# A change to a kernel

A Trainium2 kernel in Tile for eight cores. Each change is traced through the code before it is run; then its result is given, and at the end why.

## The inputs

From the reference program:

~~~python
D_MODEL = 4096
BATCH = 1
SEQ = 256
DEPTH = 1
D_MIX = D_MODEL
D_GLA = D_MIX // 2
D_S5 = D_MIX - D_GLA
GLA_HEADS = 4
GLA_DK_TOTAL = D_GLA // 2
GLA_DK = GLA_DK_TOTAL // GLA_HEADS
GLA_DV = D_GLA // GLA_HEADS
GLA_GATE_RANK = 16
GLA_GATE_TAU = 16.0
GLA_CHUNK = 64
S5_GROUP = 16
S5_GROUPS = D_S5 // S5_GROUP
S5_STATE = 64
S5_DT_MIN = 1e-3
S5_DT_MAX = 1e-1
DEEPNORM_ALPHA = (2.0 * DEPTH) ** 0.25
DEEPNORM_BETA = (8.0 * DEPTH) ** -0.25
NORM_EPS = 1e-5
SPLIT_IDX = (
    GLA_DK_TOTAL,
    2 * GLA_DK_TOTAL,
    2 * GLA_DK_TOTAL + D_GLA,
    2 * GLA_DK_TOTAL + D_GLA + GLA_GATE_RANK,
    2 * GLA_DK_TOTAL + 2 * D_GLA + GLA_GATE_RANK,
    2 * GLA_DK_TOTAL + 2 * D_GLA + GLA_GATE_RANK + D_S5,
)
D_IN = 2 * GLA_DK_TOTAL + 2 * D_GLA + GLA_GATE_RANK + 2 * D_S5
kernel_name = 'hymba_gla_s5_deepnorm_adaln'
_first_inputs = setup_float32
_narrow_inputs = setup_float32
~~~

The reference program's inputs, by name, type and shape, before any split over the cores:

~~~text
x: bfloat16 [1, 256, 4096]
c: bfloat16 [1, 4096]
w_ada: bfloat16 [1, 4096, 12288]
b_ada: bfloat16 [1, 12288]
w_in: bfloat16 [1, 4096, 10256]
w_gla_gate: bfloat16 [1, 16, 1024]
b_gla_gate: bfloat16 [1, 1024]
gla_norm_g: bfloat16 [1, 512]
s5_lambda_re: bfloat16 [1, 128, 64]
s5_lambda_im: bfloat16 [1, 128, 64]
s5_log_dt: bfloat16 [1, 128]
s5_b_re: bfloat16 [1, 128, 64, 16]
s5_b_im: bfloat16 [1, 128, 64, 16]
s5_c_re: bfloat16 [1, 128, 16, 64]
s5_c_im: bfloat16 [1, 128, 16, 64]
s5_d: bfloat16 [1, 2048]
w_glu: bfloat16 [1, 2048, 2048]
b_glu: bfloat16 [1, 2048]
w_out: bfloat16 [1, 4096, 4096]
ln_g: bfloat16 [1, 4096]
ln_b: bfloat16 [1, 4096]
~~~

## The kernel

This version passes the check below.

~~~python
import math
from concourse import mybir
import concourse.bass as bass
from concourse.libnrt import PhysicalAddress, get_dma_mask_from_physical
from concourse.replica_groups import logical_to_physical_core_id
BF = mybir.dt.bfloat16
F32 = mybir.dt.float32
ALU = mybir.AluOpType
ACT = mybir.ActivationFunctionType
ALL8 = ("core_a", "core_b", "hbm")
HEAD = ("core_a", "core_b")
ALPHA = 2.0 ** 0.25
EPS = 1e-5
TWO_PI = 2.0 * math.pi
C1 = 6.28125
C2 = TWO_PI - C1
MAGIC = 12582912.0
DEPTH = 3
def input_shard_spec():
    return {
        "x": (None, None, ALL8),
        "w_out": (None, None, ALL8),
        "w_glu": (None, None, ALL8),
        "b_glu": (None, ALL8),
        "ln_g": (None, ALL8),
        "ln_b": (None, ALL8),
        "s5_lambda_re": (None, ALL8, None),
        "s5_lambda_im": (None, ALL8, None),
        "s5_log_dt": (None, ALL8),
        "s5_b_re": (None, ALL8, None, None),
        "s5_b_im": (None, ALL8, None, None),
        "s5_c_re": (None, ALL8, None, None),
        "s5_c_im": (None, ALL8, None, None),
        "s5_d": (None, ALL8),
        "w_gla_gate": (None, None, HEAD),
        "b_gla_gate": (None, HEAD),
        "gla_norm_g": (None, "hbm"),
    }
def kernel(tc, ins, outs):
    nc = tc.nc
    V, S, G, PE, SP = nc.vector, nc.scalar, nc.gpsimd, nc.tensor, nc.sync
    out = outs[0]
    from contextlib import ExitStack
    ET = mybir.EngineType
    with ExitStack() as es:
        sb = es.enter_context(tc.sbuf_pool(name="sb", bufs=1))
        wp = es.enter_context(tc.sbuf_pool(name="wp", bufs=14))
        ps = es.enter_context(tc.psum_pool(name="ps", bufs=1))
        pscr = es.enter_context(tc.psum_pool(name="pscr", bufs=2))
        def T(shape, dt, name):
            return sb.tile(shape, dt, name=name)
        def bank(tag, dt=F32):
            n = 512 if dt == F32 else 1024
            return ps.tile([128, n], dt, name="pb_" + tag, tag=tag)
        def scr(dt=F32):
            n = 512 if dt == F32 else 1024
            return pscr.tile([128, n], dt, name="scr_" + ("f" if dt == F32 else "b"), tag="scr")
        xT_all = T([128, 8, 1088], BF, "xT_all")
        modA = [T([128, 8, 2], F32, f"modA{j}") for j in range(4)]
        qk2 = T([128, 2, 512], BF, "qk2")
        y_all = T([128, 8, 2, 256], BF, "y_all")
        ss_all = T([128, 8, 2], F32, "ss_all")
        st_all = [T([128, 8, 12], F32, f"st_all{t}") for t in range(2)]
        shared = [xT_all, *modA, qk2, y_all, ss_all, *st_all]
        xTf = xT_all[:]
        og_all = xTf[:, :, 0:512]
        os_all = xTf[:, :, 512:1024]
        og_v = og_all.rearrange("p r (a b) -> p r a b", a=2)
        os_v = os_all.rearrange("p r (a b) -> p r a b", a=2)
        yf = y_all[:].rearrange("p r a b -> p r (a b)")
        fin = [yf, og_all]
        NG = 4 + 10
        cc = es.enter_context(tc.collective(replica_groups=[list(range(8))],
                                            shared_outs=[t[:] for t in shared], sems=NG))
        sems = iter(cc.sems)
        es.enter_context(tc.manual_schedule(engines={ET.PE, ET.DVE, ET.Activation, ET.SP, ET.Pool}))
        def share(dst, src_ap):
            sem = next(sems)
            return sem, cc.remote_dma_broadcast_einops(dst, src_ap, remote_sem=sem, repeat="R p f -> S p R f"), dst
        def arrive(sem, inc, dst):
            cc.wait_inc(sem, inc, acquire=[dst])
        def gather(dst, src_ap, also=()):
            sem = next(sems)
            inc = cc.remote_dma_broadcast_einops(dst, src_ap, remote_sem=sem, repeat="R p f -> S p R f")
            cc.wait_inc(sem, inc, acquire=[dst, *also])
        def send(dst, src, sem, arm, to):
            node = arm.node_id_4
            dp = logical_to_physical_core_id(arm.logical - arm.logical % 8 + to, node)
            mask = get_dma_mask_from_physical(arm.pa.phys, dp)
            pa = PhysicalAddress.from_phys(dp)
            cc.remote_dma(dst, src, remote_sem=sem, pid=pa.pnc, routing_id=arm.pa.rid, dma_engine_mask=mask)
        def incoming(arm, frm):
            node = arm.node_id_4
            sp = logical_to_physical_core_id(arm.logical - arm.logical % 8 + frm, node)
            return get_dma_mask_from_physical(sp, arm.pa.phys).bit_count()
        def send_to_0(dst, src):
            sem = next(sems)
            for arm in tc.SwitchCoreId([ET.Pool], n=512):
                send(dst[:, arm.logical % 8, :], src, sem, arm, 0)
            return sem
        def arrive_at_0(pairs):
            for arm in tc.SwitchCoreId([ET.Pool], n=512):
                if arm.logical % 8 == 0:
                    for sem, dst in pairs:
                        cc.wait_inc(sem, sum(incoming(arm, q) for q in range(8)), acquire=[dst])
        loads = []
        def ld(o, i, depth=DEPTH):
            ld1(o, i, depth)
        def ld1(o, i, depth=DEPTH):
            bi = SP.dma_start(out=o, in_=i)
            if len(loads) >= depth:
                tc.add_manual_dep(bi.ins, loads[-depth].ins.name,
                                  mybir.DependencyInfo(mybir.DependencyClass.Sync, mybir.DependencyReason.DATA),
                                  reason="throttle")
            loads.append(bi)
            return bi
        ones_f = T([128, 128], F32, "ones_f")
        V.memset(ones_f[:], 1.0)
        ident_f = T([128, 128], F32, "ident_f")
        G.affine_select(out=ident_f[:], in_=ones_f[:], pattern=[[-1, 128]], compare_op=ALU.is_equal, fill=0.0,
                        base=0, channel_multiplier=1)
        ident = T([128, 128], BF, "ident")
        V.tensor_copy(ident[:], ident_f[:])
        ones_m = T([128, 128], BF, "ones_m")
        V.memset(ones_m[:], 1.0)
        ones_b = T([128, 1], BF, "ones_b")
        V.memset(ones_b[:], 1.0)
        w_ada, w_in, b_ada = ins["w_ada"], ins["w_in"], ins["b_ada"]
        ada_rows = w_ada[0].rearrange("(p k) n -> p k n", p=128)
        def load_ada(j, q):
            off = (pid // 4) * 4096 + (pid % 4) * 256 + 1024 * j
            t = wp.tile([128, 8, 256], BF, name="w")
            ld(t[:], ada_rows[:, 8 * q:8 * q + 8, bass.ds(off, 256)])
            return t
        def load_win(j, off, n, depth=DEPTH):
            t = wp.tile([128, 8, 256], BF, name="w")
            ld(t[:], w_in[0, 1024 * j:1024 * j + 1024, bass.ds(off, n)].rearrange("(k p) n -> p k n", p=128), depth)
            return t
        xN = T([128, 2, 512], BF, "xN")
        SP.dma_start(out=xN[:], in_=ins["x"][0].rearrange("(t p) d -> p t d", p=128))
        c_t = T([128, 32], BF, "c_t")
        SP.dma_start(out=c_t[:], in_=ins["c"][0].rearrange("(p k) -> p k", p=128))
        def load_glu(q):
            t = wp.tile([128, 8, 256], BF, name="w")
            ld(t[:], ins["w_glu"][0, 1024 * q:1024 * q + 1024, :].rearrange("(k p) n -> p k n", p=128))
            return t
        pid = SP.partition_id()
        OQK = (pid % 2) * 1024 + (pid // 2) * 256
        OV = 2048 + pid * 256
        OZG = 4112 + pid * 256
        OU = 4112 + 2048 + pid * 256
        OZS = 4112 + 4096 + pid * 256
        xTo = T([128, 1088], BF, "xTo")
        warm = T([128, 2], F32, "warm")
        S.activation(warm[:, 0:1], ones_f[:, 0:1], ACT.Tanh)
        prm = T([8, 3, 128], BF, "prm")
        ldt8 = T([8, 2], BF, "ldt8")
        b_t = T([128, 2, 8, 16], BF, "b_t")
        cn = T([128, 2, 2, 64], BF, "cn")
        bad = T([1, 4, 256], BF, "bad")
        ada_w = {0: [load_ada(0, 0)]}
        S.dma_start(out=prm[:, 0, :], in_=ins["s5_lambda_re"][0].rearrange("(j e) p -> j (e p)", e=2))
        S.dma_start(out=prm[:, 1, :], in_=ins["s5_lambda_im"][0].rearrange("(j e) p -> j (e p)", e=2))
        S.dma_start(out=ldt8[:], in_=ins["s5_log_dt"][0].rearrange("(j e) -> j e", e=2))
        ada_w[0].append(load_ada(0, 1))
        SP.dma_start(out=xTo[:, 1024:1088].rearrange("p (a n) -> p a n", a=4),
                     in_=w_in[0, bass.ds(pid * 512, 512), 4096:4112].rearrange("(a p) n -> p a n", p=128))
        S.dma_start(out=cn[:, 0], in_=ins["s5_c_re"][0].rearrange("(f g) h p -> (g h) f p", f=2))
        S.dma_start(out=cn[:, 1], in_=ins["s5_c_im"][0].rearrange("(f g) h p -> (g h) f p", f=2))
        ada_w[0].append(load_ada(0, 2))
        bsrc = b_ada[0].rearrange("(g j r n) -> g j r n", j=4, r=4, n=256)
        SP.dma_start(out=bad[:], in_=bsrc[bass.ds(pid // 4, 1), :, bass.ds(pid % 4, 1), :].rearrange("g j r n -> g j (r n)"))
        ada_w[0].append(load_ada(0, 3))
        win = {0: [load_win(0, OU, 256, 2)]}
        ada_w[1] = [load_ada(1, q) for q in range(2)]
        SP.dma_start(out=b_t[:, 0], in_=ins["s5_b_re"][0].rearrange("(j e) p h -> (e p) j h", e=2))
        SP.dma_start(out=b_t[:, 1], in_=ins["s5_b_im"][0].rearrange("(j e) p h -> (e p) j h", e=2))
        win[0].append(load_win(0, OQK, 256))
        col = T([128, 4, 2], BF, "col")
        for n, nm in enumerate(("s5_d", "b_glu", "b_gla_gate", "gla_norm_g")):
            SP.dma_start(out=col[:, n, :], in_=ins[nm][0].rearrange("(f q) -> q f", f=2))
        ada_w[1] += [load_ada(1, q) for q in range(2, 4)]
        win[0] += [load_win(0, o, 256) for o in (OV, OZG, OZS)]
        nvec = T([128, 32], F32, "nvec")
        G.iota(nvec[:], [[1, 32]], base=0, channel_multiplier=0, allow_small_or_imprecise_dtypes=True)
        s5o = {}
        for nm, shape in (("CA", [128, 2, 8, 9, 32]), ("KT", [128, 2, 8, 128])):
            s5o[nm] = T(shape, BF, nm)
            G.memset(s5o[nm][:], 0.0)
        wgg = T([128, 256], BF, "wgg")
        G.memset(wgg[:], 0.0)
        glT = T([128, 256], BF, "glT")
        G.memset(glT[:], 0.0)
        s5o["W"] = T([128, 2, 2, 8, 128], BF, "W")
        scz = T([128, 32, 32], BF, "scz")
        V.memset(scz[:], 0.0)
        mhalf = T([128, 8], F32, "mhalf")
        V.memset(mhalf[:], -0.5)
        m4 = T([128, 4], F32, "m4")
        V.memset(m4[:], 0.0)
        for j4 in range(4):
            V.memset(m4[32 * j4:32 * j4 + 32, j4:j4 + 1], 1.0)
        seg = T([128, 8, 64], F32, "seg")
        V.memset(seg[:], 1.0)
        V.memset(seg[:, :, 0:1], 0.0)
        def silu_parts(dst, z, tmp):
            S.activation(tmp, z, ACT.Tanh, scale=0.5)
            V.scalar_tensor_tensor(dst, tmp, 1.0, z, ALU.add, ALU.mult)
        ct = T([128, 32], F32, "ct")
        S.activation(ct[:], c_t[:], ACT.Tanh, scale=0.5)
        pt = scr(BF)
        ptv = pt[:].rearrange("p (a b) -> p a b", a=4)
        for i in range(4):
            for t in range(2):
                PE.transpose(ptv[:, i, 128 * t:128 * t + 128], xN[:, t, 128 * i:128 * i + 128], ident[:])
        V.tensor_copy(xTo[:, 0:1024], pt[:])
        sx = share(xTf, xTo[:])
        cf = T([128, 32], F32, "cf")
        V.tensor_scalar(cf[:], c_t[:], 0.5, None, ALU.mult)
        sc = T([128, 32], BF, "sc")
        V.scalar_tensor_tensor(sc[:], ct[:], 1.0, cf[:], ALU.add, ALU.mult)
        V.tensor_copy(scz[:, :, 0:1], sc[:].unsqueeze(2))
        hT = T([128, 32, 256], BF, "hT")
        xTv = [xT_all[:, kt // 4, 256 * (kt % 4):256 * (kt % 4) + 256] for kt in range(32)]
        gw = [xT_all[:, kt // 4, 1024 + 16 * (kt % 4):1040 + 16 * (kt % 4)] for kt in range(32)]
        prep_cm = tc.sbuf_pool(name="prep", bufs=1)
        prep_pool = prep_cm.__enter__()
        prep = s5_prep(tc, nc, T, prep_pool, scr, dict(prm=prm, ldt8=ldt8, b_t=b_t, cn=cn, ident=ident, ident_f=ident_f,
                                                       nvec=nvec, col=col, out=s5o))
        def step(n=1):
            for _ in range(n):
                next(prep, None)
        p_g = bank("b3")
        p_u = bank("b0")
        def warm_pe(n):
            for _ in range(n):
                PE.matmul(p_u[:], ones_m[:], xTo[:, 0:512], start=True, stop=True)
        def mod_out(j, pm):
            for ctile in range(2):
                PE.matmul(pm[:, ctile:ctile + 1], bad[:, j, 128 * ctile:128 * ctile + 128], ones_b[0:1, 0:1],
                          start=False, stop=True, skip_group_check=True)
            ms = T([128, 2], F32, f"ms{j}")
            S.copy(ms[:], pm)
            sm = share(modA[j][:], ms[:])
            if j == 0:
                arrive(*sx)
            arrive(*sm)
        def gemv0():
            pm = p_g[:, 256:258]
            for q in range(4):
                for k in range(8):
                    for ctile in range(2):
                        PE.matmul(pm[:, ctile:ctile + 1], ada_w[0][q][:, k, 128 * ctile:128 * ctile + 128],
                                  sc[:, 8 * q + k:8 * q + k + 1], start=(q == 0 and k == 0 and ctile == 0),
                                  stop=False, skip_group_check=True)
            mod_out(0, pm)
        rows = {}
        def gemv(j, qs):
            if 0 in qs:
                rows[j] = scr()
            for q in qs:
                for k in range(8):
                    i = 32 * (k % 4)
                    PE.matmul(rows[j][i:i + 32, 0:256], scz[:, 8 * q + k, :], ada_w[j][q][:, k, :],
                              start=(q == 0 and k < 4), stop=(q == 3 and k >= 4), skip_group_check=True,
                              tile_position=(0, i))
            if 3 in qs:
                rs = prep_pool.tile([128, 256], F32, name="mrow")
                S.copy(rs[:], rows[j][:, 0:256])
                rows[j] = rs
        def gemv_out(j):
            pm = p_g[:, 256 + 2 * j:258 + 2 * j]
            for ctile in range(2):
                PE.matmul(pm[:, ctile:ctile + 1], rows[j][:, 128 * ctile:128 * ctile + 128], ones_f[:, 0:1],
                          start=False, stop=False, skip_group_check=True)
            mod_out(j, pm)
        def make_h(j):
            s1 = T([128, 8], F32, f"s1_{j}")
            V.tensor_scalar(s1[:], modA[j][:, 4:8, :].rearrange("p r c -> p (r c)"), 1.0, None, ALU.add)
            sh = modA[j][:, 0:4, :].rearrange("p r c -> p (r c)")
            for i in range(8):
                kt = 8 * j + i
                if i % 2 == 1:
                    S.activation(hT[:, kt, :], xTv[kt], ACT.Identity, scale=s1[:, i:i + 1], bias=sh[:, i:i + 1])
                else:
                    V.tensor_scalar(hT[:, kt, :], xTv[kt], s1[:, i:i + 1], sh[:, i:i + 1], ALU.mult, ALU.add)
        p_qk = bank("b1")
        p_v = bank("b2")
        p_zg = bank("b4")
        p_zs = bank("b5")
        def acc_T(pb, w, j, ks=range(8)):
            pv = pb[:].rearrange("p (a b) -> p a b", a=2)
            for k in ks:
                kt = 8 * j + k
                for f in range(2):
                    PE.matmul(pv[:, f, :], w[:, k, 128 * f:128 * f + 128], hT[:, kt, :],
                              start=(kt == 0 and f == 0), stop=(kt == 31), skip_group_check=True)
        def acc_v(w, j, ks=range(8)):
            for k in ks:
                kt = 8 * j + k
                for t in range(2):
                    PE.matmul(p_v[:, 256 * t:256 * t + 256], hT[:, kt, 128 * t:128 * t + 128], w[:, k, :],
                              start=(kt == 0 and t == 0), stop=(kt == 31), skip_group_check=True)
        def acc_g(j):
            for kt in range(8 * j, 8 * j + 8):
                i = 32 * (kt % 4)
                PE.matmul(p_g[i:i + 16, 0:256], gw[kt], hT[:, kt, :], start=False, stop=(kt >= 28),
                          skip_group_check=True, tile_position=(0, i))
        step(2)
        gemv0()
        warm_pe(16)
        step(3)
        warm_pe(8)
        make_h(0)
        step(1)
        for i in range(4):
            SP.dma_start(out=wgg[32 * i:32 * i + 16, :], in_=ins["w_gla_gate"][0])
        win[1] = [load_win(1, OU, 256)]
        ada_w[2] = [load_ada(2, q) for q in range(2)]
        win[1].append(load_win(1, OQK, 256))
        ada_w[2] += [load_ada(2, q) for q in range(2, 4)]
        win[1] += [load_win(1, o, 256) for o in (OV, OZG, OZS)]
        badg = T([1, 512], BF, "badg")
        SP.dma_start(out=badg[:], in_=b_ada[0:1, bass.ds(pid * 512 + 8192, 512)])
        win[2] = [load_win(2, OU, 256)]
        ada_w[3] = [load_ada(3, q) for q in range(2)]
        win[2].append(load_win(2, OQK, 256))
        ada_w[3] += [load_ada(3, q) for q in range(2, 4)]
        win[2] += [load_win(2, o, 256) for o in (OV, OZG, OZS)]
        lnr = T([1, 2, 512], BF, "lnr")
        SP.dma_start(out=lnr[:, 0, :], in_=ins["ln_g"][0:1, :])
        SP.dma_start(out=lnr[:, 1, :], in_=ins["ln_b"][0:1, :])
        ones_r = T([1, 128], BF, "ones_r")
        V.memset(ones_r[:], 1.0)
        win[3] = [load_win(3, o, 256) for o in (OU, OQK, OV, OZG, OZS)]
        for j in range(3):
            wu, wqk, wv, wzg, wzs = win[j]
            acc_T(p_u, wu, j)
            acc_g(j)
            step()
            gemv(j + 1, range(0, 2))
            acc_T(p_qk, wqk, j)
            gemv(j + 1, range(2, 4))
            step()
            acc_v(wv, j, range(0, 4))
            gemv_out(j + 1)
            acc_v(wv, j, range(4, 8))
            step()
            make_h(j + 1)
            acc_T(p_zg, wzg, j)
            step()
            acc_T(p_zs, wzs, j)
        step(20)
        mask = T([128, 128], F32, "mask")
        G.affine_select(out=mask[:], in_=ones_f[:], pattern=[[1, 128]], compare_op=ALU.is_ge, fill=0.0,
                        base=0, channel_multiplier=-1)
        V.memset(mask[0:64, 64:128], 0.0)
        prep_cm.__exit__(None, None, None)
        s5 = s5o
        wo = []
        def load_wo(q):
            t = wp.tile([128, 8, 256], BF, name="w")
            tv = t[:].rearrange("p a b -> p (a b)").rearrange("p (a b) -> p a b", a=4)
            src = ins["w_out"][0, 512 * q:512 * q + 512, :].rearrange("(k p) n -> p k n", p=128)
            ld(tv, src)
            wo.append(tv)
        def load_gate(q):
            t = wp.tile([128, 8, 256], BF, name="w")
            tv = t[:].rearrange("p a b -> p (a b)").rearrange("p (a b) -> p a b", a=4)
            ld(tv, ada_rows[:, 4 * q:4 * q + 4, bass.ds(pid * 512 + 8192, 512)])
            return tv
        wgt = [load_gate(q) for q in range(4)]
        wgl = [load_glu(q) for q in range(2)]
        wgt += [load_gate(q) for q in range(4, 8)]
        for q in range(8):
            load_wo(q)
        late = es.enter_context(tc.sbuf_pool(name="late", bufs=1))
        rot = es.enter_context(tc.sbuf_pool(name="rot", bufs=8))
        def T(shape, dt, name):
            return late.tile(shape, dt, name=name)
        def X(name, shape=(128, 512)):
            return rot.tile(list(shape), F32, name=name, tag="x")
        wu, wqk, wv, wzg, wzs = win[3]
        acc_g(3)
        for i in range(4):
            S.copy(glT[32 * i:32 * i + 16, :], p_g[32 * i:32 * i + 16, 0:256])
        S.activation(warm[:, 0:1], mhalf[:, 0:1], ACT.Softplus)
        nbg = T([128, 2], F32, "nbg")
        V.tensor_scalar(nbg[:], s5["colf"][:, 2, :], -1.0, None, ALU.mult)
        acc_T(p_u, wu, 3)
        uT = T([128, 2, 256], BF, "uT")
        uTf = uT[:].rearrange("p a b -> p (a b)")
        V.tensor_copy(uTf, p_u[:])
        uz = T([128, 4, 512], BF, "uz")
        for j4 in range(4):
            V.tensor_scalar(uz[:, j4, :], uTf, m4[:, j4:j4 + 1], None, ALU.mult)
        pl = scr()
        for d in range(2):
            PE.matmul(pl[:, 256 * d:256 * d + 256], wgg[:, 128 * d:128 * d + 128], glT[:], start=(d == 0), stop=True,
                      skip_group_check=True)
        la = X("la")
        for d in range(2):
            S.activation(la[:, 256 * d:256 * d + 256], pl[:, 256 * d:256 * d + 256], ACT.Softplus, scale=-1.0,
                         bias=nbg[:, d:d + 1])
        acc_T(p_qk, wqk, 3)
        qks = T([128, 512], BF, "qks")
        V.tensor_copy(qks[:], p_qk[:])
        qsem = next(sems)
        for arm in tc.SwitchCoreId([ET.Pool], n=512):
            rank = arm.logical % 8
            for to in (rank, rank ^ 1):
                send(qk2[:, rank % 2, :], qks[:], qsem, arm, to)
            cc.wait_inc(qsem, incoming(arm, rank) + incoming(arm, rank ^ 1), acquire=[qk2[:]])
        bc = X("bc", [128, 8, 64])
        bcf = bc[:].rearrange("p a b -> p (a b)")
        V.tensor_tensor_scan(bcf, seg[:].rearrange("p a b -> p (a b)"), la[:], 0.0, ALU.mult, ALU.add)
        bd = X("bd", [128, 8, 64])
        V.tensor_tensor(bd[:], bc[:, :, 63:64].to_broadcast([128, 8, 64]), bc[:], ALU.subtract)
        eb = T([128, 512], F32, "eb")
        ei = T([128, 512], F32, "ei")
        ee = T([128, 512], F32, "ee")
        el = T([128, 8], F32, "el")
        S.activation(ei[:], bcf, ACT.Exp, scale=1.0 / 16)
        S.activation(eb[:], bcf, ACT.Exp, scale=-1.0 / 16)
        S.activation(ee[:], bd[:].rearrange("p a b -> p (a b)"), ACT.Exp, scale=-1.0 / 16)
        S.activation(el[:], bc[:, :, 63], ACT.Exp, scale=-1.0 / 16)
        P = bank("b0")
        Pv = P[:].rearrange("p (r j c) -> p r j c", r=2, j=8)
        first = True
        uzv = uz[:].rearrange("p j (f c s) -> p j f c s", f=2, s=8)
        for ft in range(2):
            for r in range(2):
                for s in range(8):
                    PE.matmul(Pv[:, r, 4 * ft:4 * ft + 4, :], s5["W"][:, ft, r, 7 - s, :], uzv[:, :, ft, :, s], start=first,
                              stop=(s == 7), skip_group_check=True)
                    first = False
        acc_v(wv, 3)
        vN = T([128, 2, 256], BF, "vN")
        S.copy(vN[:].rearrange("p a b -> p (a b)"), p_v[:])
        S.activation(warm[:, 1:2], el[:, 0:1], ACT.Gelu_apprx_tanh)
        Y = bank("b1")
        Yv = Y[:].rearrange("p (f c i) -> p f c i", f=2, c=32)
        uv = uT[:].rearrange("p f (c i) -> p f c i", i=8)
        first = True
        for ft in range(2):
            for tau in range(8):
                PE.matmul(Yv[:, ft, :, tau:8], s5["KT"][:, ft, tau, :], uv[:, ft, :, 0:8 - tau], start=first,
                          stop=False, skip_group_check=True)
                first = False
        cosb = s5["cosc"][:].unsqueeze(1).to_broadcast([128, 2, 256])
        Pf = P[:].rearrange("p (r n) -> p r n", r=2)
        t1 = X("s5t1", [128, 2, 256])
        t2 = X("s5t2", [128, 2, 256])
        sinc = s5["sinc"]
        V.tensor_tensor(t1[:], Pf, cosb, ALU.mult)
        V.tensor_tensor(t2[:, 0, :], Pf[:, 1, :], sinc[:], ALU.mult)
        V.tensor_tensor(t2[:, 1, :], Pf[:, 0, :], sinc[:], ALU.mult)
        V.tensor_tensor(t1[:, 0, :], t1[:, 0, :], t2[:, 0, :], ALU.add)
        V.tensor_tensor(t1[:, 1, :], t1[:, 1, :], t2[:, 1, :], ALU.subtract)
        R = X("s5R", [128, 2, 256])
        V.tensor_tensor_scan(R[:].rearrange("p r n -> p (r n)"), s5["dec"][:].rearrange("p r n -> p (r n)"),
                             t1[:].rearrange("p r n -> p (r n)"), 0.0, ALU.mult, ALU.add)
        t3 = X("s5t3", [128, 2, 256])
        V.tensor_tensor(t3[:], R[:], cosb, ALU.mult)
        V.tensor_tensor(t2[:, 0, :], R[:, 1, :], sinc[:], ALU.mult)
        V.tensor_tensor(t2[:, 1, :], R[:, 0, :], sinc[:], ALU.mult)
        St = T([128, 2, 8, 32], BF, "s5S")
        Sf = St[:].rearrange("p r j c -> p r (j c)")
        V.tensor_tensor(Sf[:, 0, :], t3[:, 0, :], t2[:, 0, :], ALU.subtract)
        V.tensor_tensor(Sf[:, 1, :], t3[:, 1, :], t2[:, 1, :], ALU.add)
        acc_T(p_zg, wzg, 3)
        for i in range(8):
            for j in range(8):
                ft, j4 = j // 4, j % 4
                for r in range(2):
                    PE.matmul(Yv[32 * j4:32 * j4 + 32, ft, 1:32, i], s5["CA"][:, r, j, i + 1, :], St[:, r, j, 0:31],
                              start=False, stop=(i == 7 and r == 1), skip_group_check=True,
                              tile_position=(0, 32 * j4))
        yT = T([128, 512], BF, "yT")
        S.activation(yT[:], Y[:], ACT.Gelu_apprx_tanh)
        gather(yf, yT[:], also=[og_all])
        pgt = bank("b3")
        def gate(qs):
            for q in qs:
                for k in range(4):
                    PE.matmul(pgt[32 * k:32 * k + 32, :], scz[:, 4 * q + k, :], wgt[q][:, k, :], start=(q == 0),
                              stop=(q == 7), skip_group_check=True, tile_position=(0, 32 * k))
        qd = T([128, 512], BF, "qd")
        ki = T([128, 512], BF, "ki")
        ke = T([128, 512], BF, "ke")
        V.tensor_tensor(ke[:], qk2[:, 1, :], ee[:], ALU.mult)
        V.tensor_tensor(ki[:], qk2[:, 1, :], ei[:], ALU.mult)
        V.scalar_tensor_tensor(qd[:], qk2[:, 0, :], 1.0 / 16, eb[:], ALU.mult, ALU.mult)
        pk = scr(BF)
        for t in range(2):
            for d in range(2):
                PE.transpose(pk[:, 256 * t + 128 * d:256 * t + 128 * d + 128], ke[:, 256 * d + 128 * t:256 * d + 128 * t + 128],
                             ident[:])
        keN = T([128, 2, 256], BF, "keN")
        S.copy(keN[:].rearrange("p a b -> p (a b)"), pk[:, 0:512])
        pa = scr()
        for t in range(2):
            for d in range(2):
                o = 256 * d + 128 * t
                PE.matmul(pa[:, 128 * t:128 * t + 128], ki[:, o:o + 128], qd[:, o:o + 128],
                          start=(t == 0 and d == 0), stop=(d == 1), skip_group_check=True)
        at = T([128, 2, 128], BF, "at")
        V.tensor_tensor(at[:], pa[:, 0:256].rearrange("p (t i) -> p t i", t=2),
                        mask[:].unsqueeze(1).to_broadcast([128, 2, 128]), ALU.mult)
        acc_T(p_zs, wzs, 3, range(0, 4))
        tz = X("tz")
        zg = T([128, 512], F32, "zg")
        Sf32, Sb = [], []
        po = None
        for c in range(3):
            r0 = 64 * (c % 2)
            pU = scr()
            for d in range(2):
                PE.matmul(pU[:, 256 * d:256 * d + 256], keN[r0:r0 + 64, c // 2, 128 * d:128 * d + 128],
                          vN[r0:r0 + 64, c // 2, :], start=(d == 0), stop=True, skip_group_check=True)
            sf = T([128, 2, 256], F32, f"Sf{c}")
            sbb = T([128, 2, 256], BF, f"Sb{c}")
            if c == 0:
                V.tensor_copy(sf[:].rearrange("p a b -> p (a b)"), pU[:])
            else:
                for d in range(2):
                    V.scalar_tensor_tensor(sf[:, d, :], Sf32[-1][:, d, :], el[:, 4 * d + c:4 * d + c + 1],
                                           pU[:, 256 * d:256 * d + 256], ALU.mult, ALU.add)
            V.tensor_copy(sbb[:].rearrange("p a b -> p (a b)"), sf[:].rearrange("p a b -> p (a b)"))
            Sf32.append(sf)
            Sb.append(sbb)
            if c == 0:
                po = bank("b2")
                first = True
                for e in range(2):
                    for t in range(2):
                        PE.matmul(po[:, 256 * e + 128 * t:256 * e + 128 * t + 128], vN[:, t, 128 * e:128 * e + 128], at[:, t, :],
                                  start=first, stop=False, skip_group_check=True)
                        first = False
                S.activation(tz[:], p_zg[:], ACT.Tanh, scale=0.5)
                acc_T(p_zs, wzs, 3, range(4, 8))
            else:
                for e in range(2):
                    for d in range(2):
                        PE.matmul(po[:, 256 * e + 64 * c:256 * e + 64 * c + 64], Sb[c - 1][:, d, 128 * e:128 * e + 128],
                                  qd[:, 256 * d + 64 * c:256 * d + 64 * c + 64], start=False, stop=(d == 1),
                                  skip_group_check=True)
                gate([0, 1] if c == 1 else [2])
        V.scalar_tensor_tensor(zg[:], tz[:], 1.0, p_zg[:], ALU.add, ALU.mult)
        c = 3
        for e in range(2):
            for d in range(2):
                PE.matmul(po[:, 256 * e + 64 * c:256 * e + 64 * c + 64], Sb[c - 1][:, d, 128 * e:128 * e + 128],
                          qd[:, 256 * d + 64 * c:256 * d + 64 * c + 64], start=False, stop=(d == 1),
                          skip_group_check=True)
        osq = T([128, 512], BF, "osq")
        S.activation(osq[:], po[:], ACT.Square)
        gate([3])
        pss = scr()
        first = True
        for t in range(2):
            for e in range(2):
                PE.matmul(pss[:, t:t + 1], osq[:, 256 * e + 128 * t:256 * e + 128 * t + 128], ones_b[:, 0:1],
                          start=first, stop=(e == 1), skip_group_check=True)
                first = False
        ssl = T([128, 2], F32, "ssl")
        V.tensor_copy(ssl[:], pss[:, 0:2])
        gather(ss_all[:], ssl[:])
        gnh = T([128, 2], F32, "gnh")
        V.tensor_scalar(gnh[:], s5["colf"][:, 3, :], 0.5, None, ALU.mult)
        ogb = T([128, 2, 256], BF, "ogb")
        for e in range(2):
            V.scalar_tensor_tensor(ogb[:, e, :], zg[:, 256 * e:256 * e + 256], gnh[:, e:e + 1],
                                   po[:, 256 * e:256 * e + 256], ALU.mult, ALU.mult)
        gather(og_all, ogb[:].rearrange("p e t -> p (e t)"))
        zs = T([128, 512], F32, "zs")
        tz2 = X("tz2")
        silu_parts(zs[:], p_zs[:], tz2[:])
        pgl = bank("b0")
        def glu(kts):
            for kt in kts:
                for f in range(2):
                    PE.matmul(pgl[:, 256 * f:256 * f + 256], wgl[kt // 8][:, kt % 8, 128 * f:128 * f + 128],
                              y_all[:, kt // 2, kt % 2, :], start=(kt == 0 and f == 0), stop=(kt == 15),
                              skip_group_check=True)
        glu(range(0, 8))
        gate([4])
        glu(range(8, 16))
        bgh = T([128, 2], F32, "bgh")
        V.tensor_scalar(bgh[:], s5["colf"][:, 1, :], 0.5, None, ALU.mult)
        gt = X("gt")
        for f in range(2):
            S.activation(gt[:, 256 * f:256 * f + 256], pgl[:, 256 * f:256 * f + 256], ACT.Tanh, scale=0.5,
                         bias=bgh[:, f:f + 1])
        V.scalar_tensor_tensor(gt[:], gt[:], 1.0, yT[:], ALU.add, ALU.mult)
        osb = T([128, 512], BF, "osb")
        V.scalar_tensor_tensor(osb[:], gt[:], 0.25, zs[:], ALU.mult, ALU.mult)
        gather(os_all, osb[:])
        rs = T([128, 4, 2], F32, "rs")
        ssp = ss_all[:].rearrange("p (h b) t -> p h b t", b=2)
        V.tensor_tensor(rs[:], ssp[:, :, 0, :], ssp[:, :, 1, :], ALU.add)
        V.tensor_scalar(rs[:], rs[:], 1.0 / 512, EPS, ALU.mult, ALU.add)
        G.tensor_tensor(rs[:].rearrange("p h t -> p (h t)"), rs[:].rearrange("p h t -> p (h t)"), mhalf[:], ALU.pow)
        gate([5])
        pln = scr()
        PE.matmul(pln[:], ones_r[:], lnr[:, 0, :], start=True, stop=True)
        lng = T([128, 512], BF, "lng")
        S.copy(lng[:], pln[:])
        lngn = X("lngn")
        S.mul(lngn[:], pln[:], -1.0)
        pln2 = scr()
        PE.matmul(pln2[:], ones_r[:], lnr[:, 1, :], start=True, stop=True)
        lnb = T([128, 512], BF, "lnb")
        S.copy(lnb[:], pln2[:])
        gate([6, 7])
        gr = T([128, 512], BF, "gr")
        S.copy(gr[:], pgt[:])
        def proj(pm, kt, t, start, stop, lo=None):
            src = og_v if kt < 16 else os_v
            k2 = kt % 16
            n, lo = (512, 0) if lo is None else (256, lo)
            PE.matmul(pm[:, 0:n], src[:, k2 // 2, k2 % 2, 128 * t:128 * t + 128], wo[kt // 4][:, kt % 4, lo:lo + n],
                      start=start, stop=stop, skip_group_check=True)
        acc = [T([128, 512], F32, f"acc{t}") for t in range(2)]
        heads = (("b1", "b4"), ("b2", "b0"))
        for h in range(4):
            for t in range(2):
                ph = bank(heads[h % 2][t])
                for kt in range(4 * h, 4 * h + 4):
                    proj(ph, kt, t, kt == 4 * h, kt == 4 * h + 3)
                if h == 0:
                    V.tensor_scalar(acc[t][:], ph[:], rs[:, h, t:t + 1], None, ALU.mult)
                else:
                    V.scalar_tensor_tensor(acc[t][:], ph[:], rs[:, h, t:t + 1], acc[t][:], ALU.mult, ALU.add)
            if h == 0:
                pgb = scr()
                PE.matmul(pgb[:], ones_m[:], gr[:], start=True, stop=False)
                PE.matmul(pgb[:], ones_r[:], badg[:], start=False, stop=True)
                gb = T([128, 512], F32, "gb")
                S.copy(gb[:], pgb[:])
        pm = [[bank("b3"), bank("b5")], [bank("b1"), bank("b4")]]
        ax = [X("ax0"), X("ax1")]
        for t in range(2):
            S.mul(ax[t][:], xN[:, t, :], ALPHA)
        V.tensor_tensor(acc[0][:], acc[0][:], gb[:], ALU.mult)
        V.tensor_tensor(acc[0][:], acc[0][:], ax[0][:], ALU.add)
        G.tensor_tensor(acc[1][:], acc[1][:], gb[:], ALU.mult)
        G.tensor_tensor(acc[1][:], acc[1][:], ax[1][:], ALU.add)
        r = [X("r0"), X("r1")]
        rg = [X("rg0"), X("rg1")]
        st = [T([128, 12], F32, f"st{t}") for t in range(2)]
        mv = T([128, 2, 2], F32, "mv")
        rstd = T([128, 2], F32, "rstd")
        yo = T([128, 2, 512], BF, "yo")
        def resid(t, h):
            c = slice(256 * h, 256 * h + 256)
            V.tensor_tensor(r[t][:, c], pm[t][h][:, 0:256], gb[:, c], ALU.mult)
            V.tensor_tensor(r[t][:, c], r[t][:, c], acc[t][:, c], ALU.add)
            V.bn_stats(st[t][:, 6 * h:6 * h + 6], r[t][:, c])
        def aggr(t):
            V.bn_aggr(mv[:, t, :], st_all[t][:].rearrange("p r s -> p (r s)"))
            V.tensor_scalar(rstd[:, t:t + 1], mv[:, t, 1:2], EPS, None, ALU.add)
            G.tensor_tensor(rstd[:, t:t + 1], rstd[:, t:t + 1], mhalf[:, 0:1], ALU.pow)
        def normed(t):
            V.scalar_tensor_tensor(rg[t][:], lngn[:], mv[:, t, 0:1], rg[t][:], ALU.mult, ALU.add)
            V.scalar_tensor_tensor(yo[:, t, :], rg[t][:], rstd[:, t:t + 1], lnb[:], ALU.mult, ALU.add)
            return send_to_0(fin[t], yo[:, t, :])
        def mix(t, q, hs=range(2)):
            for h in hs:
                for kt in range(4 * q, 4 * q + 4):
                    proj(pm[t][h], kt, t, kt == 16, kt == 31, 256 * h)
        mix(0, 4)
        mix(0, 5)
        mix(1, 4)
        mix(0, 6)
        mix(0, 7)
        c = [slice(256 * h, 256 * h + 256) for h in range(2)]
        V.tensor_tensor(r[0][:, c[0]], pm[0][0][:, 0:256], gb[:, c[0]], ALU.mult)
        V.tensor_tensor(r[0][:, c[0]], r[0][:, c[0]], acc[0][:, c[0]], ALU.add)
        V.tensor_tensor(r[0][:, c[1]], pm[0][1][:, 0:256], gb[:, c[1]], ALU.mult)
        V.bn_stats(st[0][:, 0:6], r[0][:, c[0]])
        V.tensor_tensor(r[0][:, c[1]], r[0][:, c[1]], acc[0][:, c[1]], ALU.add)
        V.bn_stats(st[0][:, 6:12], r[0][:, c[1]])
        s0 = share(st_all[0][:], st[0][:])
        G.tensor_tensor(rg[0][:], r[0][:], lng[:], ALU.mult)
        for h in range(2):
            for q in (5, 6, 7):
                mix(1, q, [h])
            resid(1, h)
        arrive(*s0)
        s1 = share(st_all[1][:], st[1][:])
        aggr(0)
        f0 = normed(0)
        V.tensor_tensor(rg[1][:], r[1][:], lng[:], ALU.mult)
        arrive(*s1)
        aggr(1)
        arrive_at_0([(f0, fin[0])])
        f1 = normed(1)
        arrive_at_0([(f1, fin[1])])
        with tc.If(pid < 1):
            for t in range(2):
                SP.dma_start(out=out[0, 128 * t:128 * t + 128, :].rearrange("p (r n) -> p r n", r=8), in_=fin[t])
def s5_prep(tc, nc, T_out, prep, scr, a):
    def T(shape, dt, name):
        return prep.tile(shape, dt, name=name)
    V, S, G, PE = nc.vector, nc.scalar, nc.gpsimd, nc.tensor
    ident, ident_f, nvec, o = a["ident"], a["ident_f"], a["nvec"], a["out"]
    prm, ldt8, b_t, cn = a["prm"], a["ldt8"], a["b_t"], a["cn"]
    BAs = [prep.tile([128, 8, 4, 2, 16], BF, name=f"BA{i}") for i in range(4)]
    for t in BAs:
        G.memset(t[:], 0.0)
    V.tensor_copy(prm[:, 2, :].rearrange("p (e q) -> p e q", e=2), ldt8[:].unsqueeze(2).to_broadcast([8, 2, 64]))
    pp = scr(BF)
    for n in range(3):
        PE.transpose(pp[:, 8 * n:8 * n + 8], prm[:, n, :], ident[0:8, 0:8])
    pr = T([128, 3, 8], F32, "pr")
    V.tensor_copy(pr[:].rearrange("p a b -> p (a b)"), pp[:, 0:24])
    lr, li = pr[:, 0, :], pr[:, 1, :]
    dt = T([128, 8], F32, "dt")
    S.activation(dt[:], pr[:, 2, :], ACT.Exp)
    zr = T([128, 8], F32, "zr")
    zi = T([128, 8], F32, "zi")
    V.tensor_tensor(zr[:], lr, dt[:], ALU.mult)
    V.tensor_tensor(zi[:], li, dt[:], ALU.mult)
    def reduce_angle(dst, x, k, shift):
        if shift:
            V.tensor_scalar(dst, x, shift, None, ALU.add)
            x = dst
        V.tensor_scalar(k, x, 1.0 / TWO_PI, MAGIC, ALU.mult, ALU.add)
        V.tensor_scalar(k, k, MAGIC, None, ALU.subtract)
        V.scalar_tensor_tensor(dst, k, -C1, x, ALU.mult, ALU.add)
        V.scalar_tensor_tensor(dst, k, -C2, dst, ALU.mult, ALU.add)
        V.tensor_scalar(dst, dst, 3.1415925, -3.1415925, ALU.min, ALU.max)
    yield
    k8 = T([128, 8], F32, "k8")
    r1 = T([128, 8], F32, "r1")
    reduce_angle(r1[:], zi[:], k8[:], 0.0)
    ph = T([128, 8], F32, "ph")
    V.tensor_scalar(ph[:], r1[:], 8.0, None, ALU.mult)
    reduce_angle(ph[:], ph[:], k8[:], 0.0)
    N1 = 72
    ang = T([128, N1 + 256], F32, "ang")
    nb = nvec[:, 0:9].unsqueeze(1).to_broadcast([128, 8, 9])
    cb = nvec[:, 0:32].unsqueeze(1).to_broadcast([128, 8, 32])
    V.tensor_tensor(ang[:, 0:N1].rearrange("p (j n) -> p j n", j=8), r1[:].unsqueeze(2).to_broadcast([128, 8, 9]), nb, ALU.mult)
    V.tensor_tensor(ang[:, N1:N1 + 256].rearrange("p (j n) -> p j n", j=8), ph[:].unsqueeze(2).to_broadcast([128, 8, 32]),
                    cb, ALU.mult)
    kk = T([128, N1 + 256], F32, "kk")
    sn = T_out([128, N1 + 256], F32, "sn")
    cs = T_out([128, N1 + 256], F32, "cs")
    reduce_angle(sn[:], ang[:], kk[:], 0.0)
    yield
    reduce_angle(cs[:], ang[:], kk[:], math.pi / 2)
    mg = T([128, 8, 9], F32, "mg")
    V.tensor_tensor(mg[:], zr[:].unsqueeze(2).to_broadcast([128, 8, 9]), nb, ALU.mult)
    S.activation(mg[:], mg[:], ACT.Exp)
    yield
    S.activation(sn[:], sn[:], ACT.Sin)
    S.activation(cs[:], cs[:], ACT.Sin)
    o["cosc"], o["sinc"] = _View(cs[:, N1:N1 + 256]), _View(sn[:, N1:N1 + 256])
    al = T([128, 8, 9], F32, "al")
    be = T([128, 8, 9], F32, "be")
    V.tensor_tensor(al[:], mg[:], cs[:, 0:N1].rearrange("p (j n) -> p j n", j=8), ALU.mult)
    V.tensor_tensor(be[:], mg[:], sn[:, 0:N1].rearrange("p (j n) -> p j n", j=8), ALU.mult)
    dec = T_out([128, 2, 8, 32], F32, "dec")
    V.tensor_copy(dec[:].rearrange("p r j c -> p r j c"),
                  mg[:, :, 8:9].unsqueeze(1).to_broadcast([128, 2, 8, 32]))
    V.memset(dec[:].rearrange("p r j c -> p (r j) c")[:, :, 0:1], 0.0)
    o["dec"] = _View(dec[:].rearrange("p r j c -> p r (j c)"))
    cd = T([128, 4, 2, 64], BF, "cd")
    V.tensor_copy(cd[:], cn[:].rearrange("p a b c -> p (a b) c").unsqueeze(2).to_broadcast([128, 4, 2, 64]))
    yield
    pc = scr(BF)
    for n in range(4):
        PE.transpose(pc[:, 128 * n:128 * n + 128], cd[:, n].rearrange("p a b -> p (a b)"), ident[:])
    Cc = T([128, 16, 16], F32, "Cc")
    pcv = pc[:, 0:512].rearrange("p (n e h) -> p n e h", n=16, e=2)
    for e in range(2):
        V.tensor_copy(Cc[64 * e:64 * e + 64], pcv[64 * e:64 * e + 64, :, e, :])
    Cn = T([128, 16, 16], F32, "Cn")
    V.tensor_scalar(Cn[:], Cc[:], -1.0, None, ALU.mult)
    nr = T([128, 8], F32, "nr")
    V.tensor_scalar(nr[:], al[:, :, 1], 1.0, None, ALU.subtract)
    ni = be[:, :, 1]
    den = T([128, 8], F32, "den")
    tA = T([128, 8], F32, "tA")
    V.tensor_tensor(den[:], lr, lr, ALU.mult)
    V.tensor_tensor(tA[:], li, li, ALU.mult)
    V.tensor_tensor(den[:], den[:], tA[:], ALU.add)
    V.reciprocal(den[:], den[:])
    f = T([128, 2, 8], F32, "f")
    V.tensor_tensor(f[:, 0, :], nr[:], lr, ALU.mult)
    V.tensor_tensor(tA[:], ni, li, ALU.mult)
    V.tensor_tensor(f[:, 0, :], f[:, 0, :], tA[:], ALU.add)
    V.tensor_tensor(f[:, 0, :], f[:, 0, :], den[:], ALU.mult)
    V.tensor_tensor(f[:, 1, :], ni, lr, ALU.mult)
    V.tensor_tensor(tA[:], nr[:], li, ALU.mult)
    V.tensor_tensor(f[:, 1, :], f[:, 1, :], tA[:], ALU.subtract)
    V.tensor_tensor(f[:, 1, :], f[:, 1, :], den[:], ALU.mult)
    yield
    colf = T_out([128, 4, 2], F32, "colf")
    V.tensor_copy(colf[:], a["col"][:])
    o["colf"] = colf
    frb = f[:, 0, :].unsqueeze(2).to_broadcast([128, 8, 16])
    fib = f[:, 1, :].unsqueeze(2).to_broadcast([128, 8, 16])
    bb = T([128, 2, 8, 16], F32, "bb")
    tB = T([128, 8, 16], F32, "tB")
    V.tensor_tensor(bb[:, 0], b_t[:, 0], frb, ALU.mult)
    V.tensor_tensor(tB[:], b_t[:, 1], fib, ALU.mult)
    V.tensor_tensor(bb[:, 0], bb[:, 0], tB[:], ALU.subtract)
    V.tensor_tensor(bb[:, 1], b_t[:, 1], frb, ALU.mult)
    V.tensor_tensor(tB[:], b_t[:, 0], fib, ALU.mult)
    V.tensor_tensor(bb[:, 1], bb[:, 1], tB[:], ALU.add)
    B2b = T([128, 16, 2, 16], BF, "B2b")
    V.memset(B2b[:], 0.0)
    bbv = bb[:].rearrange("p r j h -> p (r j) h")
    for e in range(2):
        V.tensor_copy(B2b[64 * e:64 * e + 64, :, e, :], bbv[64 * e:64 * e + 64])
    B2f = B2b[:].rearrange("p n e h -> p n (e h)")
    CA, KT, W = o["CA"], o["KT"], o["W"]
    sh8 = [128, 4, 8, 16]
    pend = None
    for ft in range(2):
        js = slice(4 * ft, 4 * ft + 4)
        ab = al[:, js, 0:8].unsqueeze(3).to_broadcast(sh8)
        bb_ = be[:, js, 0:8].unsqueeze(3).to_broadcast(sh8)
        bre = bb[:, 0, js, :].unsqueeze(2).to_broadcast(sh8)
        bim = bb[:, 1, js, :].unsqueeze(2).to_broadcast(sh8)
        for r, (x, y, op) in enumerate(((bre, bim, ALU.subtract), (bim, bre, ALU.add))):
            yield
            u1 = prep.tile(sh8, F32, name="u1")
            u2 = prep.tile(sh8, F32, name="u2")
            V.tensor_tensor(u1[:], x, ab, ALU.mult)
            V.tensor_tensor(u2[:], y, bb_, ALU.mult)
            BA = BAs[2 * ft + r]
            for e in range(2):
                q = slice(64 * e, 64 * e + 64)
                V.tensor_tensor(BA[q, :, :, e, :].rearrange("p n j h -> p j n h"), u1[q], u2[q], op)
            if pend is not None:
                pend()
            def pend(ft=ft, r=r, BA=BA):
                pw = scr(BF)
                for n in range(8):
                    PE.transpose(pw[:, 128 * n:128 * n + 128], BA[:, n].rearrange("p j e h -> p (j e h)"), ident[:])
                S.copy(W[:, ft, r].rearrange("p n q -> p (n q)"), pw[:])
    sh9 = [128, 4, 9, 16]
    for ft in range(2):
        js = slice(4 * ft, 4 * ft + 4)
        ab = al[:, js, :].unsqueeze(3).to_broadcast(sh9)
        bb_ = be[:, js, :].unsqueeze(3).to_broadcast(sh9)
        cre, cnre = Cc[:, 4 * ft:4 * ft + 4, :], Cn[:, 4 * ft:4 * ft + 4, :]
        cnim = Cn[:, 8 + 4 * ft:8 + 4 * ft + 4, :]
        for r, (x, y) in enumerate(((cre, cnim), (cnim, cnre))):
            yield
            u1 = prep.tile(sh9, F32, name="v1")
            u2 = prep.tile(sh9, F32, name="v2")
            V.tensor_tensor(u1[:], x.unsqueeze(2).to_broadcast(sh9), ab, ALU.mult)
            V.tensor_tensor(u2[:], y.unsqueeze(2).to_broadcast(sh9), bb_, ALU.mult)
            for e in range(2):
                q = slice(64 * e, 64 * e + 64)
                V.tensor_tensor(CA[q, r, js, :, 16 * e:16 * e + 16], u1[q], u2[q], ALU.add)
            if pend is not None:
                pend()
                pend = None
    yield
    pk = scr()
    for j in range(8):
        ft, j4 = j // 4, j % 4
        for r in range(2):
            PE.matmul(pk[32 * j4:32 * j4 + 32, 256 * ft:256 * ft + 256], B2f[:, 8 * r + j, :],
                      CA[:, r, j, 0:8, :].rearrange("p n h -> p (n h)"), start=(ft == 0 and r == 0), stop=(r == 1),
                      skip_group_check=True, tile_position=(0, 32 * j4))
    for j4 in range(4):
        S.copy(KT[32 * j4:32 * j4 + 32, :, :, 32 * j4:32 * j4 + 32],
               pk[32 * j4:32 * j4 + 32, :].rearrange("p (f t h) -> p f t h", f=2, t=8))
    for ft in range(2):
        V.scalar_tensor_tensor(KT[:, ft, 0, :], ident_f[:], colf[:, 0, ft:ft + 1], KT[:, ft, 0, :], ALU.mult, ALU.add)
class _View:
    def __init__(self, ap):
        self.ap = ap
    def __getitem__(self, key):
        if key == slice(None):
            return self.ap
        return self.ap[key]
~~~

## The check

Each version is built for the chip and then run in the instruction-level simulator with its race detector on. The run must end, and the outputs must be finite and agree with the reference within bounds. A version can fail by a data race, a semaphore race, a deadlock, NaN or inf, wrong values, a read of memory that it has not written, or a refusal by the build. The simulator fills memory that was never written with NaN and refuses most reads of bytes that still belong to an earlier tile. Tile gives a tile its slot at its first write; tiles of one tag take their slots in the order in which the code first writes them, while other ready work may be reordered; a deadlock over slots is found when the kernel is built. The race detector takes semaphore waits and drains, with what follows from them, as order. Queue order serves between TensorE's matmuls and transposes, except in the row-tile case below; on another engine it does not order a compute instruction's write after an earlier compute instruction's read, whatever the distance. It also counts as data races, when nothing orders them, two engines on one PSUM bank and 32-partition quadrant, reads included; two matmuls from different row tiles of one tiling mode into one bank and quadrant; and two Pool instructions in which different Q7 cores both read or both write the same 16 partitions, the cores being counted from each operand's start partition. A wait on an engine's compute instruction covers its earlier compute instructions. Most reads of SBUF or PSUM bytes last written under another tensor's name are refused, padding included.

## Change 1, to the kernel above

~~~diff
--- before.py
+++ after.py
@@ -59,17 +59,18 @@
         modA = [T([128, 8, 2], F32, f"modA{j}") for j in range(4)]
         qk2 = T([128, 2, 512], BF, "qk2")
         y_all = T([128, 8, 2, 256], BF, "y_all")
-        ss_all = T([128, 8, 2], F32, "ss_all")
         st_all = [T([128, 8, 12], F32, f"st_all{t}") for t in range(2)]
-        shared = [xT_all, *modA, qk2, y_all, ss_all, *st_all]
+        shared = [xT_all, *modA, qk2, y_all, *st_all]
         xTf = xT_all[:]
         og_all = xTf[:, :, 0:512]
-        os_all = xTf[:, :, 512:1024]
+        os_all = xTf[:, :, 544:1056]
+        ogs_all = xTf[:, :, 0:516]
+        ss_all = xTf[:, :, 512:516].bitcast(F32)
         og_v = og_all.rearrange("p r (a b) -> p r a b", a=2)
         os_v = os_all.rearrange("p r (a b) -> p r a b", a=2)
         yf = y_all[:].rearrange("p r a b -> p r (a b)")
         fin = [yf, og_all]
-        NG = 4 + 10
+        NG = 4 + 9
         cc = es.enter_context(tc.collective(replica_groups=[list(range(8))],
                                             shared_outs=[t[:] for t in shared], sems=NG))
         sems = iter(cc.sems)
@@ -478,7 +479,7 @@
                               tile_position=(0, 32 * j4))
         yT = T([128, 512], BF, "yT")
         S.activation(yT[:], Y[:], ACT.Gelu_apprx_tanh)
-        gather(yf, yT[:], also=[og_all])
+        gather(yf, yT[:], also=[ogs_all])
         pgt = bank("b3")
         def gate(qs):
             for q in qs:
@@ -504,12 +505,16 @@
                 o = 256 * d + 128 * t
                 PE.matmul(pa[:, 128 * t:128 * t + 128], ki[:, o:o + 128], qd[:, o:o + 128],
                           start=(t == 0 and d == 0), stop=(d == 1), skip_group_check=True)
+        tz = X("tz")
+        S.activation(tz[:], p_zg[:], ACT.Tanh, scale=0.5)
+        gnh = T([128, 2], F32, "gnh")
+        V.tensor_scalar(gnh[:], s5["colf"][:, 3, :], 0.5, None, ALU.mult)
         at = T([128, 2, 128], BF, "at")
         V.tensor_tensor(at[:], pa[:, 0:256].rearrange("p (t i) -> p t i", t=2),
                         mask[:].unsqueeze(1).to_broadcast([128, 2, 128]), ALU.mult)
+        zg = T([128, 512], F32, "zg")
+        V.scalar_tensor_tensor(zg[:], tz[:], 1.0, p_zg[:], ALU.add, ALU.mult)
         acc_T(p_zs, wzs, 3, range(0, 4))
-        tz = X("tz")
-        zg = T([128, 512], F32, "zg")
         Sf32, Sb = [], []
         po = None
         for c in range(3):
@@ -537,7 +542,6 @@
                         PE.matmul(po[:, 256 * e + 128 * t:256 * e + 128 * t + 128], vN[:, t, 128 * e:128 * e + 128], at[:, t, :],
                                   start=first, stop=False, skip_group_check=True)
                         first = False
-                S.activation(tz[:], p_zg[:], ACT.Tanh, scale=0.5)
                 acc_T(p_zs, wzs, 3, range(4, 8))
             else:
                 for e in range(2):
@@ -546,15 +550,18 @@
                                   qd[:, 256 * d + 64 * c:256 * d + 64 * c + 64], start=False, stop=(d == 1),
                                   skip_group_check=True)
                 gate([0, 1] if c == 1 else [2])
-        V.scalar_tensor_tensor(zg[:], tz[:], 1.0, p_zg[:], ALU.add, ALU.mult)
         c = 3
         for e in range(2):
             for d in range(2):
                 PE.matmul(po[:, 256 * e + 64 * c:256 * e + 64 * c + 64], Sb[c - 1][:, d, 128 * e:128 * e + 128],
                           qd[:, 256 * d + 64 * c:256 * d + 64 * c + 64], start=False, stop=(d == 1),
                           skip_group_check=True)
+        ogb = T([128, 516], BF, "ogb")
         osq = T([128, 512], BF, "osq")
         S.activation(osq[:], po[:], ACT.Square)
+        for e in range(2):
+            V.scalar_tensor_tensor(ogb[:, 256 * e:256 * e + 256], zg[:, 256 * e:256 * e + 256], gnh[:, e:e + 1],
+                                   po[:, 256 * e:256 * e + 256], ALU.mult, ALU.mult)
         gate([3])
         pss = scr()
         first = True
@@ -563,16 +570,8 @@
                 PE.matmul(pss[:, t:t + 1], osq[:, 256 * e + 128 * t:256 * e + 128 * t + 128], ones_b[:, 0:1],
                           start=first, stop=(e == 1), skip_group_check=True)
                 first = False
-        ssl = T([128, 2], F32, "ssl")
-        V.tensor_copy(ssl[:], pss[:, 0:2])
-        gather(ss_all[:], ssl[:])
-        gnh = T([128, 2], F32, "gnh")
-        V.tensor_scalar(gnh[:], s5["colf"][:, 3, :], 0.5, None, ALU.mult)
-        ogb = T([128, 2, 256], BF, "ogb")
-        for e in range(2):
-            V.scalar_tensor_tensor(ogb[:, e, :], zg[:, 256 * e:256 * e + 256], gnh[:, e:e + 1],
-                                   po[:, 256 * e:256 * e + 256], ALU.mult, ALU.mult)
-        gather(og_all, ogb[:].rearrange("p e t -> p (e t)"))
+        V.tensor_copy(ogb[:, 512:516].bitcast(F32), pss[:, 0:2])
+        gather(ogs_all, ogb[:])
         zs = T([128, 512], F32, "zs")
         tz2 = X("tz2")
         silu_parts(zs[:], p_zs[:], tz2[:])
@@ -597,7 +596,7 @@
         V.scalar_tensor_tensor(osb[:], gt[:], 0.25, zs[:], ALU.mult, ALU.mult)
         gather(os_all, osb[:])
         rs = T([128, 4, 2], F32, "rs")
-        ssp = ss_all[:].rearrange("p (h b) t -> p h b t", b=2)
+        ssp = ss_all.rearrange("p (h b) t -> p h b t", b=2)
         V.tensor_tensor(rs[:], ssp[:, :, 0, :], ssp[:, :, 1, :], ALU.add)
         V.tensor_scalar(rs[:], rs[:], 1.0 / 512, EPS, ALU.mult, ALU.add)
         G.tensor_tensor(rs[:].rearrange("p h t -> p (h t)"), rs[:].rearrange("p h t -> p (h t)"), mhalf[:], ALU.pow)
~~~

### Trace

1. Hunks in order.
 - Shared buffers: `ss_all` stops being a tile. It becomes `xTf[:, :, 512:516].bitcast(F32)`. `os_all` moves from 512:1024 to 544:1056, and `ogs_all` is 0:516. `NG` goes from 14 to 13.
 - The y gather: `also=[og_all]` becomes `also=[ogs_all]`.
 - `tz`, `gnh` and `zg` move up to around `at`. They read bank b4 and `colf`, and use tag "x" once.
 - The old `tz` activation (in the c == 0 trip) and the old `zg` line are removed.
 - `ogb` becomes [128, 516] BF. Its two products are issued right after `osq`, reading bank b2.
 - `ssl`, the `ss_all` gather and the old `ogb` block are removed. A copy of `pss[:, 0:2]` into `ogb[:, 512:516].bitcast(F32)` and one `gather(ogs_all, ogb[:])` replace them.
 - `ssp` reads `ss_all.rearrange` without `[:]`.

2. Semaphore count. `next(sems)` is called by sx (1), by four `mod_out` calls for j = 0..3 (5), by qsem (6), the y gather (7), the ogs gather (8), the os gather (9), s0 (10), s1 (11), f0 (12) and f1 (13). That is 13 and `NG` = 13. The old code had one more gather, hence 14. Each semaphore still has one wait and one set of increments.

3. Shapes and bytes. A row of `xT_all` holds 1088 BF elements for each r. `ogs_all` takes bytes 0..1031 and `os_all` bytes 1088..2111 of 2176, so they are disjoint and in bounds. The F32 view starts at byte 1024 with an r stride of 2176 bytes, both multiples of 4, and is [128, 8, 2], which is the old `ss_all` shape. `ogb[:, 512:516]` starts at byte 1024 and gives [128, 2] in F32, matching `pss[:, 0:2]`. The Trainium skill requires an operand to start at a multiple of its element size; this holds. `ssp` splits 8 into (h b) with b = 2, giving [128, 4, 2, 2], and `ssp[:, :, 0, :]` is [128, 4, 2], as `rs` needs.

4. Does the gather carry fp32 bits intact? Source and destination are both BF, so nothing is cast, and 1032 bytes per partition move as they are. The low half of an fp32 sum may look like a bf16 NaN, but no arithmetic instruction reads those bytes as BF: `proj` reads columns 0:512 and 544:1056, and `ssp` reads 512:516 as F32. `V.tensor_copy` writes in F32. Whether the simulator inspects DMA payloads for NaN patterns is not shown; a plain copy gives no printed reason for it.

5. Are all 516 columns of `ogb` written before the gather? For e = 0, V writes 0:256, for e = 1 256:512, and the copy writes 512:516. All are in one tile, and the gather follows in code with a tracked read-after-write. No column is left NaN.

6. Can a remote og write land on x data that a core still reads? Columns 512:516 hold the start of x for kt%4 = 2, read by `make_h` on V. On core r the y send follows `yT`, which follows the `Y` matmuls. These follow on PE the accumulations for win j = 0..2 and the start of j = 3, and `hT` feeds them; the `acc_T(p_u, wu, 3)` that gives `uT` reads every `hT` tile of group 3. So all `make_h` reads of core r precede its y send. The sender's y wait acquires `[yf, ogs_all]`, now including 512:516, so its og broadcast is ordered after y has arrived from all cores. Closed by `gather(yf, yT[:], also=[ogs_all])`.

7. Can a remote os write land on gate weights still being read? `os_all` newly covers 1024:1056, that is `gw` for kt%4 = 0 and 1. The last reader is `acc_g(3)`, before `acc_T(p_u, wu, 3)` on PE. The Trainium skill says matmuls start and complete in program order, so `acc_g(3)` is complete before `Y`, and hence before core r's y send. The sender's `osb` depends on `gt`, on `pgl`, on `y_all`, which is read only after the y wait. The os write therefore follows every reader on every core. `os_all` is absent from `also`, but that data chain orders it.

8. Final sends. `fin[1]` is still `og_all`, 0:512. On core 0 it is overwritten after s1 from every core has arrived, and core 0's own s1 share follows its `mix` calls and head products. `ss_all` at 512:516 lies outside and is read long before.

9. Moved `tz` and `zg`. `acc_T(p_zg, wzg, 3)` precedes the CA loop, so p_zg holds its last write (kt = 31). S reads b4 into `tz`; V then reads `tz` and b4. The read of `tz` makes V wait for S, so S and V are never on b4 together. `zg` has one PSUM input. PE meanwhile writes b5 (p_zs), a different bank. b4 is next taken by `bank("b4")` in the heads loop for h = 0, t = 1, later in code than `zg`.

10. Tag "x" with 8 slots. First writes run la, bc, bd, s5t1, s5t2, s5R, s5t3, tz: slots 1 to 8. `tz2` is the ninth and needs la's slot, last read by the scan. Moving `tz` up does not change the order, and no wait is added on a later instruction. The S queue has keN's copy, then `tz`, needing only earlier PE work; V's `zg` needs only `tz`. No cycle.

11. Bank b2: `osq` on S and the `ogb` products on V both read `po`, and no data dependence now separates them. Formerly V waited through `pss`. Could they collide? The Trainium skill says two engines on one bank and quadrant raise PSUM_COLLISION, reads against reads included. Here both reads are of the same tile `po`, and the automatic bank-level tracking serializes any same-bank pair of two engines within a tensor. `S.activation(osq[:], po[:], ACT.Square)` comes first in code, so V is given a wait on it. `manual_schedule` fixes the order; the printed code gives no sign that it drops dependencies. PE touches b3 and the scr banks at that time, not b2.

12. `pss`: V's copy reads it after the PE writes, as the old `ssl` did. The scr sequence is unchanged: pU three times, pss, pln. `gnh` is written on V well before `ogb`, and the same-engine read is a tracked dependency. The waits that left with the `ss_all` gather guarded only `ss_all`; its readers now depend on the ogs wait, which acquires 512:516 under the same tensor, so `rs` follows it.

13. Weighing. No certain fault was found. The riskiest new access is the pair of S and V reads of b2 in step 11, closed by same-tensor bank serialization. Second is the remote write into 1024:1056, closed by the y dependency, and third the BF transport of fp32 bits. The forecast is a pass, with the remaining doubt on a bank race or a payload check.

Verdict before the run: it passes the check (chance of passing: 77 in 100).

### Result

The version produced NaN or inf.

~~~text
concourse.bass_interp.WorkerFailure: Worker process crashed during simulation: 2 (exit code 1), 3 (exit code 1), 4 (exit code 1), 7 (exit code 1)
Worker 2 raised bass_rust.NonfiniteError: ogb_3024 has 1 nan elements, 0.0015140503875968993%
(The other workers' errors are in this exception's `raised`, and on stderr.)
~~~

## Trying a fix

Worker 2 reports 1 NaN element in `ogb_3024`. The printed 0.0015140503875968993% is 1 in 66048, which is 128 * 516, the whole tile counted in BF elements. One unwritten column would be 128 elements. `V.tensor_copy(ogb[:, 512:516].bitcast(F32), pss[:, 0:2])` puts each fp32 sum over two BF columns. The low half is arbitrary mantissa bits, and all ones in its exponent field read as a BF NaN or inf. `gather(ogs_all, ogb[:])` likely is the BF read that meets it, the payload doubt that step 4 set aside. The repair here is to send only finite BF values and keep the precision and the single gather. A high and a low BF part fill the same four columns, and the receiver adds them in F32. This also cleans `xT_all`, which retyping the source alone would not.

~~~diff
--- before.py
+++ after.py
@@ -66,5 +66,5 @@
         os_all = xTf[:, :, 544:1056]
         ogs_all = xTf[:, :, 0:516]
-        ss_all = xTf[:, :, 512:516].bitcast(F32)
+        ss_all = xTf[:, :, 512:516]
         og_v = og_all.rearrange("p r (a b) -> p r a b", a=2)
         os_v = os_all.rearrange("p r (a b) -> p r a b", a=2)
@@ -571,5 +571,6 @@
                           start=first, stop=(e == 1), skip_group_check=True)
                 first = False
-        V.tensor_copy(ogb[:, 512:516].bitcast(F32), pss[:, 0:2])
+        V.tensor_copy(ogb[:, 512:514], pss[:, 0:2])
+        V.tensor_tensor(ogb[:, 514:516], pss[:, 0:2], ogb[:, 512:514], ALU.subtract)
         gather(ogs_all, ogb[:])
         zs = T([128, 512], F32, "zs")
@@ -597,5 +598,7 @@
         gather(os_all, osb[:])
         rs = T([128, 4, 2], F32, "rs")
-        ssp = ss_all.rearrange("p (h b) t -> p h b t", b=2)
+        sst = T([128, 8, 2], F32, "sst")
+        V.tensor_tensor(sst[:], ss_all[:, :, 0:2], ss_all[:, :, 2:4], ALU.add)
+        ssp = sst[:].rearrange("p (h b) t -> p h b t", b=2)
         V.tensor_tensor(rs[:], ssp[:, :, 0, :], ssp[:, :, 1, :], ALU.add)
         V.tensor_scalar(rs[:], rs[:], 1.0 / 512, EPS, ALU.mult, ALU.add)
~~~

Every BF column sent is now a rounded finite value, so neither `ogb` nor `xT_all` can show a NaN made of mantissa bits. Two BF parts keep about 16 bits of each sum, ample for `rs`. `sst` adds 64 bytes per partition, and the semaphore count stays 13. The subtraction has one PSUM input. What remains is a race that the crash hid, on bank b2 or on columns 1024:1056; the orders in steps 7 and 11 make it unlikely. Chance of passing: 88 in 100.

The patched version passed the check.

The pass confirms that two finite BF parts per sum get through the check, and it shows no race on bank b2 or on columns 1024:1056. It does not show which instruction met the NaN, and the patched version was not run on a chip. The patch only satisfies the check: the bitcast version moved the same sums bit for bit and read them back as F32, so the patch mends no wrong value in them. The single gather stays. Given up are the low bits of each fp32 sum and two more V instructions. The three hunks were tested only together.

## Why change 1 failed

The rule that decides the case is that a tile is examined in the dtype in which it is read, here bf16. It is read from the message's element count; which instruction set off the scan is not printed. The low 16 bits of an fp32 number are arbitrary mantissa bits, and as bf16 they are NaN or inf in about 1 pattern in 256. Before the change `ssl` and `ss_all` were F32 tiles, so those bits were never an element of their own.

On a chip only the checker objects: the gather moves bf16 to bf16 without a cast, `proj` reads `og_all` and `os_all`, and `ssp` reads the four columns as F32. Not run there.

The trace in hindsight. Step 4 went wrong. It saw that "The low half of an fp32 sum may look like a bf16 NaN", then rested on "no arithmetic instruction reads those bytes as BF" and "a plain copy gives no printed reason for it". It did not allow for `ogb` being examined as bf16, although the gather reads all of `ogb` as bf16. The check says that NaN or inf fails a version. `ogb = T([128, 516], BF, "ogb")` gives the declared dtype, and 128 × 2 low halves at about 1 in 256 make a hit likely on each core. Step 5's "No column is left NaN" considered only unwritten columns.

Step 9's order on b4, in which V's read of `tz` makes it wait for S, stands. Step 2's 13 semaphores and step 3's byte ranges recount correctly. Step 13 did keep "a payload check" as a doubt but ranked the BF transport third, behind a race on b2 that the passing run of the patched version does not show.

To carry over. When a change packs fp32 values into a bf16 tile through a bitcast, treat each low half as a bf16 number that the simulator's non-finite scan may read, and estimate how many will have all exponent bits set.
